# A change to a kernel

A Trainium2 kernel in raw Bass. Each change is traced through the code before it is run; then its result is given, and at the end why.

## The inputs

From the reference program:

~~~python
D_MODEL = 1024
BATCH = 1
SEQ = 512
DEPTH = 1
A_HEADS = 8
A_HEAD_DIM = 64
A_WIDTH = A_HEADS * A_HEAD_DIM
DILATED_PATTERNS = ((128, 1), (512, 4), (2048, 16))
BAND_BLOCK = 128
REL_BUCKETS = 32
REL_MAX_DIST = 2048
M_HEADS = 8
M_NOPE = 64
M_ROPE = 32
M_V = 64
M_Q_LORA = 768
M_KV_LORA = 256
M_WIDTH = M_HEADS * M_V
ROPE_THETA = 10000.0
Q_BLOCK = 128
D_FF = -(-8 * D_MODEL // (3 * 256)) * 256
N_MOD = 6
EPS = 1e-6
NEG_INF = -1e30
IN_SIZES = (3 * A_WIDTH, M_Q_LORA, M_KV_LORA, M_ROPE, D_MODEL, D_MODEL)
IN_WIDTH = 3 * A_WIDTH + M_Q_LORA + M_KV_LORA + M_ROPE + 2 * D_MODEL
IN_SPLIT_POINTS = (3 * A_WIDTH,
                   3 * A_WIDTH + M_Q_LORA,
                   3 * A_WIDTH + M_Q_LORA + M_KV_LORA,
                   3 * A_WIDTH + M_Q_LORA + M_KV_LORA + M_ROPE,
                   3 * A_WIDTH + M_Q_LORA + M_KV_LORA + M_ROPE + D_MODEL)
DEPTH_2 = 2
GRID_W = 64
CTX_LEN = 256
MIX_WIDTH = D_MODEL
FOURIER_WIDTH = MIX_WIDTH // 4
F_OFF = 0
def setup_inputs(seed=0):
    out = dict(first_inputs(seed))
    for name, value in second_inputs(seed + 1).items():
        if name != "x":
            out[name + "_2"] = value
    return out
def setup_inputs(seed=0):
    import zlib
    import numpy as np
    out = dict(_drawn_inputs(seed))
    spreads = {}
    factors = {'rel_bias': 3.728,
     'b_ada': 2.903,
     'g_mix': 8.0,
     'g_q_lora': 8.0,
     'g_kv_lora': 8.0,
     'g_ffn': 3.269,
     'ctx_2': 4.459,
     'norm1_g_2': 8.0,
     'norm2_g_2': 6.864,
     'q_norm_g_2': 8.0,
     'k_norm_g_2': 8.0}
    for name, (base, spread) in spreads.items():
        noise = np.random.default_rng([zlib.crc32(name.encode()), seed]).standard_normal(out[name].shape)
        drawn = base * np.exp(spread * noise) if base else spread * noise
        out[name] = __import__('jax').numpy.asarray(drawn.astype(out[name].dtype))
    for name, factor in factors.items():
        out[name] = (out[name] * factor).astype(out[name].dtype)
    return out
~~~

## The kernel

This version passes the check below. Parts that the changes do not touch are left out, as marked.

~~~python
from contextlib import ExitStack
import numpy as np
import concourse.bass as bass
from concourse import mybir
NCONST = 11
P = 128
D = 1024
DC = D // P
T, TC = 512, 4
C, CC = 256, 2
A = T + C
AC = TC + CC
EPS = 1e-6
NEG = -1e30
HA, HD = 8, 64
HM, NOPE, ROPE, MV = 8, 64, 32, 64
# ... lines 17 to 22 left out
LAYERS = 2
HQ, HKV, HB = 4, 2, 128
NE = 16
CAPX, CAPC = 2 * T // NE, 2 * C // NE
# ... lines 27 to 33 left out
AX = mybir.AxisListType.X
# ... lines 35 to 56 left out
        self.slots, self.at, self.pos = slots, {}, 0
        self.used = [0] * slots
        self.body = None
    def add(self, stage, n=1):
        for i in range(n):
            s = self.pos % self.slots
            self.at[(stage, i)] = [s, self.used[s], 0]
            if self.body is not None:
                self.body.append((stage, i))
            self.used[s] += 1
            self.pos += 1
# ... lines 68 to 71 left out
        self.body, self.before = [], list(self.used)
# ... lines 73 to 81 left out
SET = {"x": dict(n=CAPX, parts=P // CAPX, w=D * CAPX // P, tok=T, tc=TC, t0=0, at=0),
       "c": dict(n=CAPC, parts=P // CAPC, w=D * CAPC // P, tok=C, tc=CC, t0=TC, at=T)}
def plan():
    b, r = Ring(BANKS), Ring(SLOTS)
    def side(stage, t):
        for s in SIDE_AT.get((stage, t), ()):
            n, j = SIDE[s]
            if j == 0 and n > 0:
# ... lines 90 to 101 stand in the diff
    for t in range(2):
        r.add(("va", t)); b.add(("va", t), TC); side("va", t)
    def attn(tag, heads, qi, segs, kc):
        b.add((tag, "S", 0), qi * segs)
        for h in range(heads):
            if h + 1 < heads:
                b.add((tag, "S", h + 1), qi * segs)
            b.add((tag, "T", h), kc)
            b.add((tag, "O", h))
# ... lines 111 to 139 left out
    for i in range(LAYERS):
        sets = SETS[i]
# ... lines 142 to 154 left out
        for s in sets:
            nk = A if s == "x" else C
            attn((i, s), HQ, SET[s]["tc"], 2 if s == "x" else 1, nk // P)
        for t in range(4):
            r.add((i, "out", t)); b.add((i, "out", t), 2 * len(sets))
# ... lines 160 to 166 stand in the diff
            b.at[((i, "ht"), k)] = b.next_step()
        b.add((i, "posT"))
        def gather(e):
# ... lines 170 to 201 left out
def constants():
# ... lines 203 to 211 left out
    count = (delta >= 0) * ((delta <= 128) * 1 + (delta % 4 == 0) * 1 + (delta % 16 == 0) * 1)
# ... lines 213 to 231 left out
    row, col = (n // 64).astype(np.float32), (n % 64).astype(np.float32)
# ... lines 233 to 250 left out
        for m, at in ((T, 0), (C, T)):
# ... lines 252 to 257 left out
def build(nc, I, out):
    bank_plan, ring_plan = plan()
    with ExitStack() as ctx:
# ... lines 261 to 267 left out
        HT = sb("HT", [P, DC, A])
        WN = 22016
        W = sb("W", [P, WN])
        acc = sb("acc", [P, 2, D])
        inv = sb("inv", [P, 512])
        ident, ones = sb("ident", [P, P]), sb("ones", [P, 512])
# ... lines 274 to 278 left out
        wr = sb("wr", [P, LAYERS, DC, NE])
# ... lines 280 to 286 left out
        stat = sb("stat", [P, 6, 2, TC])
        freq = sb("freq", [P, 2])
        relT = sb("relT", [P, HA])
        rev_dram = nc.dram_tensor("rev_bias", (HA, RL), F32).ap()
        full = [sem(f"bank_full{i}") for i in range(BANKS)]
# ... lines 292 to 301 stand in the diff
        class Counts:
            def __init__(self, own=None):
                self.own, self.n = own, 0
                self.seen, self.it, self.per, self.given = {}, None, {}, {}
            def grown(self, value, per):
                return value if self.it is None else self.it * per + value
            def next(self, name, k=1):
                self.seen[name] = self.seen.get(name, 0) + k
                return S[name], self.grown(self.seen[name], self.per.get(name, 0))
            def stepped(self):
                self.n += 1
                return S[self.own]
            def steps(self):
                return S[self.own], self.grown(self.n, self.per.get(self.own, 0))
# ... lines 316 to 332 left out
            def bank(self, stage, i=0):
                return ps[bank_plan.at[(stage, i)][0]]
            def fills(self, stage, i=0):
                return full[bank_plan.at[(stage, i)][0]]
            def freed(self, stage, i=0):
                return free[bank_plan.at[(stage, i)][0]]
            def full(self, stage, i=0):
                s, u, per = bank_plan.at[(stage, i)]
                return full[s], self.grown(u + 1, per)
            def read(self, stage, i=0, before=False, after=0):
                s, u, per = bank_plan.at[(stage, i)]
                v = u + 1 - (per if before else 0) + (per * (after - 1) if after else 0)
                assert v > 0
                return free[s], self.grown(v, per)
            def free(self, stage, i=0, after=()):
                s, u, per = bank_plan.at[(stage, i)]
                want = {s: (u, per)}
                for stage2, i2, before in after:
                    s2, u2, per2 = bank_plan.at[(stage2, i2)]
                    u2 += 1 - (per2 if before else 0)
                    want[s2] = (max(u2, want.get(s2, (0, 0))[0]), per2)
                return [(free[s2], self.grown(u2, per2)) for s2, (u2, per2) in want.items() if u2 > 0]
# ... lines 355 to 364 left out
            def spent(self, stage, i=0):
                s, u, per = ring_plan.at[(stage, i)]
                return used[s], self.grown(u + 1, per)
# ... lines 368 to 371 left out
        QKA, VA = wv(4096, 8, T), wv(8192, TC, 512)
        QM, KM, VM = wv(4096, HM, T), wv(8192, HM, T), wv(12288, TC, 512)
        CQ, CKV = wv(14336, 6, T), wv(17408, 2, T)
        P1 = wv(14336, 8, 512)
        PT1 = wv(18432, 4, 512)
        MB = wv(20480, 2, 512)
        MASK = MB[:, 0:1, :]
# ... lines 379 to 384 left out
        ctok = W[:, 4096:4096 + 2 * D].rearrange("p (t d) -> p t d", d=D)
# ... lines 386 to 388 left out
        RTMP = wv(19456, 2, T)
# ... lines 390 to 392 left out
        QKB = wv(3072, 6, A)
# ... lines 394 to 401 left out
        P2 = wv(9216, 2 * TC, A)
        PT2 = wv(15360, AC, 512)
        HTOK = wv(0, AC, D)
        LG = wv(6144, AC, NE)
# ... lines 406 to 409 left out
        AT = W[0:NE, 6656:6656 + A]
        MK = W[0:NE, 7424:7424 + A]
        RK = W[0:NE, 8192:8192 + A]
        at = 9472
# ... lines 414 to 429 left out
        def _(sp):
            me = Counts()
            def put(stage, i, src, dst):
                for tile_used, count in me.vacant(stage, i):
                    sp.wait_ge(tile_used, count)
                sp.dma_start(dst(me.slot(stage, i)), src).then_inc(me.landed(stage, i)[0], 16)
# ... lines 436 to 438 left out
            def rows(w, k0, c0=0, n=D):
                return w[k0 * P:(k0 + 2) * P, c0:c0 + n].rearrange("(k p) n -> p k n", p=P), \
                    (lambda t: t[:, 0:2 * n].rearrange("p (k n) -> p k n", k=2))
            def side(stage, t):
                for s in SIDE_AT.get((stage, t), ()):
                    n, j = SIDE[s]
                    blk, v, _ = VECTORS[n]
# ... lines 446 to 451 stand in the diff
            w_in = I["w_in"][0]
            for t in range(4):
# ... lines 454 to 500 left out
            for t in range(TC):
                sp.wait_ge(*me.next("fin_ready", 1))
                sp.dma_start(out[0, t * P:(t + 1) * P, :], HTOK[:, t, :]).then_inc(S["out_stored"], 16)
            sp.wait_ge(S["out_stored"], 16 * TC)
        @block.gpsimd
        def _(pool):
            me = Counts()
            k = 0
            pool.wait_ge(S["rows_loaded"], 16 * (len(ROWS) + 1))
# ... lines 510 to 516 stand in the diff
                             (wp[:, 0], I["w_pool_2"][0].rearrange("(g h) c d -> (h c) g d", h=2)),
                             (wp[:, 1], I["w_pool_2"][1].rearrange("(g h) c d -> (h c) g d", h=2)),
                             (wr[:, 0], I["w_router_2"][0].rearrange("(k p) n -> p k n", p=P)),
                             (wr[:, 1], I["w_router_2"][1].rearrange("(k p) n -> p k n", p=P))):
                pool.dma_start(dst, src).then_inc(S["consts_loaded"], 16)
                k += 1
            assert k == NCONST
            pool.wait_ge(*me.next("rev_ready"))
            pool.dma_start(rev_dram, REV).then_inc(S["rev_stored"], 16)
            pool.wait_ge(S["rev_stored"], 16)
            for h in range(HA):
                if h >= 2:
                    pool.wait_ge(S["smax_ready"], TC * (h - 1))
                src = bass.AP(rev_dram.tensor, h * RL, [[1, P], [1, 512]])
                pool.dma_start(MB[:, h % 2, :], src).then_inc(S[f"bias_loaded{h % 2}"], 16)
            pool.wait_ge(S["smax_ready"], TC * HA)
            pool.dma_start(MASK[:, 0, :], I["causal"]).then_inc(S["mask_loaded"], 16)
            pool.wait_ge(S["merged"], 1)
            pool.dma_start(rope[:, :, :].rearrange("p a b -> p (a b)"), I["axial"]).then_inc(S["axial_loaded"], 16)
# ... lines 536 to 543 left out
        def _(act):
# ... lines 545 to 547 left out
            for name, n in ROWS:
                src = I[name]
                dst = prow[r % P:r % P + n, r // P, :]
                act.dma_start(dst, src).then_inc(S["rows_loaded"], 16)
                r += n
            act.dma_start(POSI[NOPE:QK, :], I["positions"].to_broadcast([ROPE, T])).then_inc(S["pos_loaded"], 16)
            act.dma_start(relT[0:BUCKETS, :], I["rel_bias"].rearrange("h b -> b h"),
                          allow_slow_non_contiguous=True).then_inc(S["pos_loaded"], 16)
            def norm(*streams):
# ... lines 557 to 560 left out
                for n, cnt, src, sq, iv, b, dst, stands in streams:
                    act.wait_ge(*me.next("ms_ready"))
                    act.activation(iv, iv, ACT.Sqrt).then_inc(S["inv_ready"], 1)
                for n, cnt, src, sq, iv, b, dst, stands in streams:
                    if b is not None:
# ... lines 566 to 589 stand in the diff
                        exps(h + 1)
                    for kc in range(kc_n):
                        q0 = P * kc if causal else 0
                        act.wait_ge(*me.full((tag, "T", h), kc))
                        b = me.bank((tag, "T", h), kc)
                        act.activation(ptbuf[:, kc, q0:P * qi_n], b[:, q0:P * qi_n], ACT.Copy).then_inc(
                            me.freed((tag, "T", h), kc), 1)
            act.wait_ge(*me.next("pcol_ready"))
# ... lines 598 to 600 left out
            for c in range(DC):
                act.wait_ge(*me.full("xin", 2 * c))
                b = me.bank("xin", 2 * c)
                act.activation(XC[:, c, 0:T], b[:, :], ACT.Copy).then_inc(me.freed("xin", 2 * c), 1)
                act.wait_ge(*me.full("xin", 2 * c + 1))
                b = me.bank("xin", 2 * c + 1)
                act.activation(XC[:, c, T:A], b[:, 0:C], ACT.Copy).then_inc(me.freed("xin", 2 * c + 1), 1)
# ... lines 608 to 611 left out
            act.wait_ge(*me.next("ang_ready"))
            act.activation(rope[NOPE:QK, 1, :], ANG[NOPE:QK, 2, :], ACT.Sin).then_inc(S["sincos_ready"], 1)
            act.wait_ge(*me.next("ang_ready"))
# ... lines 615 to 620 left out
            for t in range(4):
                for j in range(2):
                    act.wait_ge(*me.full(("uq", t), j))
                    b = me.bank(("uq", t), j)
# ... lines 625 to 631 stand in the diff
                        act.wait_ge(*me.next("merged"))
                    for k in range(2):
                        act.wait_ge(*me.full(("merge", t), 4 * j + 2 * k + 1))
# ... lines 635 to 637 left out
            act.wait_ge(*me.next("merged"))
# ... lines 639 to 648 left out
            for i in range(LAYERS):
# ... lines 650 to 659 left out
                for t in (2, 3, 4):
                    for k in range(in_banks(i, t)):
                        ch, a0, n = next(units)
# ... lines 663 to 683 left out
                for s in sets:
                    n, a0 = SET[s]["tok"], SET[s]["at"]
                    for k in range(SET[s]["tc"]):
                        act.wait_ge(*me.full((i, "f1", s), k))
                        b = me.bank((i, "f1", s), k)
                        act.activation(UB[:, k, :], b[:, :], ACT.Copy).then_inc(me.freed((i, "f1", s), k), 1)
                    for f in range(2):
                        act.wait_ge(*me.full((i, "f2", s), f))
                        b = me.bank((i, "f2", s), f)
                        act.activation(FR[:, f, a0:a0 + n], b[:, 0:n], ACT.Copy).then_inc(me.freed((i, "f2", s), f), 1)
                    for f in range(2):
                        act.wait_ge(*me.full((i, "f3", s), f))
                        b = me.bank((i, "f3", s), f)
                        act.activation(HT[:, f, a0:a0 + n], b[:, 0:n], ACT.Copy).then_inc(me.freed((i, "f3", s), f), 1)
                for s in sets:
                    attn((i, s), HQ, SET[s]["tc"], A if s == "x" else C, (A if s == "x" else C) // P, P2, PT2, False,
                         float(np.float32(HB ** -0.5)))
                out_of = lambda c, k: me.read((i, "out", c // 2), len(sets) * (c % 2) + k)
                streams = [(T, DC, x1, lambda c: SQX[:, c, 0:T], inv[:, :], lambda c: mod2[:, i, 0, 3, c:c + 1], hx,
                            lambda c: out_of(c, 0)),
# ... lines 704 to 709 stand in the diff
                act.activation(lg, lg, ACT.Exp).then_inc(S["ex_ready"], 1)
                for k in range(2 * na):
                    act.wait_ge(*me.full((i, "ht"), k))
                    b = me.bank((i, "ht"), k)
                    act.activation(HTOK[:, k // 2, 512 * (k % 2):512 * (k % 2) + 512], b[:, :], ACT.Copy).then_inc(
                        me.freed((i, "ht"), k), 1)
                def turn(e, par):
                    for s in sets:
# ... lines 718 to 720 left out
                        act.activation(E["XS" + s][:, par * w:(par + 1) * w], b[:, 0:w], ACT.Copy).then_inc(
# ... lines 722 to 747 left out
        def _(dve):
# ... lines 749 to 783 left out
            def ada(stage, j_tile, j, csets):
                dve.wait_ge(*me.landed(stage, j_tile))
                tile = me.slot(stage, j_tile).rearrange("p (k n) -> p k n", k=2)
                for kk in range(2):
                    kc = 2 * j + kk
                    for s, c0 in enumerate(csets):
                        col = cond[:, c0 + kc:c0 + kc + 1]
                        if kc == 0:
                            ins = v.tensor_scalar(acc[:, s, :], tile[:, kk, :], col, None, ALU.mult)
                        else:
                            dve.wait_ge(*me.steps())
                            ins = v.scalar_tensor_tensor(acc[:, s, :], tile[:, kk, :], col, acc[:, s, :],
# ... lines 796 to 858 left out
            for dst, turn_, shift in ((2, 0.0, 0.0), (3, 0.25, float(np.pi / 2))):
# ... lines 860 to 872 left out
                v.scalar_tensor_tensor(ANG[R_, dst, :], ANG[R_, 1, :], -C3, ANG[R_, dst, :],
                                                ALU.mult, ALU.add).then_inc(me.stepped(), 1)
                dve.wait_ge(*me.steps())
                v.tensor_scalar(ANG[R_, dst, :], ANG[R_, dst, :], shift, 3.1415925, ALU.add, ALU.min).then_inc(me.stepped(), 1)
                dve.wait_ge(*me.steps())
                v.tensor_scalar(ANG[R_, dst, :], ANG[R_, dst, :], -3.1415925, None, ALU.max)\
                    .then_inc(S["ang_ready"], 1)
            dve.wait_ge(*me.next("sincos_ready", 2))
            v.tensor_scalar(rope[R_, 1, :], rope[R_, 1, :], freq[R_, 1:2], None, ALU.mult).then_inc(me.stepped(), 1)
            for t in range(4):
                for j in range(2):
                    dve.wait_ge(*me.full(("qk", t), j))
                    b = me.bank(("qk", t), j)
                    ins = v.tensor_scalar(QKA[:, 2 * t + j, :], b[:, :], HD ** -0.5, None, ALU.mult) if t < 2 \
                        else v.tensor_copy(QKA[:, 2 * t + j, :], b[:, :])
                    ins.then_inc(me.freed(("qk", t), j), 1)
                side("qk", t)
            for t in range(2):
                for k in range(TC):
                    dve.wait_ge(*me.full(("va", t), k))
# ... lines 893 to 899 stand in the diff
                        n = P * (qi + 1) if causal else nk
                        part = lambda k: stat[:, k, h % 2, qi:qi + 1]
                        for sg in range(segs):
                            dve.wait_ge(*me.full((tag, "S", h), qi * segs + sg))
                            b = me.bank((tag, "S", h), qi * segs + sg)
                            w = min(n, 512 * sg + 512) - 512 * sg
                            if scale == 1.0:
                                v.reduce_max(part(0), b[:, 0:w], AX, negate=True).then_inc(S["smax_ready"], 1)
                            else:
                                v.reduce_max(part((3, 5)[sg]), b[:, 0:w], AX).then_inc(me.stepped(), 1)
                        if scale != 1.0:
                            dve.wait_ge(*me.steps())
                            other = part(5) if segs == 2 else part(3)
                            v.tensor_scalar(part(0), part(3), other, -scale, ALU.max, ALU.mult).then_inc(
                                S["smax_ready"], 1)
                def divide(h):
                    for qi in range(qi_n):
                        n = P * (qi + 1) if causal else nk
                        row = pbuf[:, TC * (h % 2) + qi, 0:n]
                        for sg in range(segs):
                            dve.wait_ge(*me.read((tag, "S", h), qi * segs + sg))
                        if segs == 2:
                            v.tensor_tensor(stat[:, 1, h % 2, qi:qi + 1], stat[:, 1, h % 2, qi:qi + 1],
                                            stat[:, 4, h % 2, qi:qi + 1], ALU.add).then_inc(me.stepped(), 1)
                            dve.wait_ge(*me.steps())
                        v.reciprocal(stat[:, 2, h % 2, qi:qi + 1], stat[:, 1, h % 2, qi:qi + 1]).then_inc(
                            me.stepped(), 1)
                        dve.wait_ge(*me.steps())
# ... lines 928 to 959 stand in the diff
                        rows(h + 1)
                    dve.wait_ge(*me.full((tag, "O", h)))
# ... lines 962 to 968 stand in the diff
                    dve.wait_ge(*me.full(("cq", t), j))
                    b = me.bank(("cq", t), j)
# ... lines 971 to 986 left out
            def rotate(rng, src, dst, bankname, i, n, sig):
# ... lines 988 to 994 left out
                ins = v.tensor_tensor(dst, RTMP[rng, 0, 0:n], RTMP[rng, 1, 0:n], ALU.add)
# ... lines 996 to 998 left out
                else:
                    ins.then_inc(me.signs(sig), 1)
# ... lines 1001 to 1011 left out
            for h in range(HM):
# ... lines 1013 to 1015 left out
            for k in range(TC):
                dve.wait_ge(*me.full("vm", k))
# ... lines 1018 to 1025 stand in the diff
                    for k in range(2):
                        dve.wait_ge(*me.full(("merge", t), 4 * j + 2 * k))
                        b = me.bank(("merge", t), 4 * j + 2 * k)
                        dve.wait_ge(*me.read(("merge", t), 4 * j + 2 * k + 1))
                        v.tensor_tensor(GS[:, 2 + k, :], b[:, :], GS[:, k, :], ALU.mult).then_inc(
# ... lines 1031 to 1033 left out
                    v.tensor_tensor(MERGED[:, 2 * t + j, :], GS[:, 2, :], GS[:, 3, :], ALU.add)\
                        .then_inc(S["merged"], 1)
                    dve.wait_ge(S["merged"], 2 * t + j + 1)
            def add_back(stage, i, c, gate, s):
# ... lines 1038 to 1041 left out
                v.scalar_tensor_tensor(xs, b[:, 0:o["tok"]], gate[:, c:c + 1], xs, ALU.mult, ALU.add).then_inc(
# ... lines 1043 to 1062 left out
            for i in range(LAYERS):
# ... lines 1064 to 1071 left out
                for t in (2, 3, 4):
                    for k in range(in_banks(i, t)):
                        ch, a0, n = next(units)
# ... lines 1075 to 1096 left out
                for s in sets:
                    o = SET[s]
                    n, a0 = o["tok"], o["at"]
# ... lines 1100 to 1103 left out
                    for g in range(2):
# ... lines 1105 to 1118 left out
                        dve.wait_ge(*me.steps())
                        v.tensor_tensor(d, d, invcount[:, g, a0:a0 + n], ALU.mult).then_inc(me.stepped(), 1)
                        dve.wait_ge(*me.steps())
                        v.tensor_tensor(d, d, PB[:, g, a0:a0 + n], ALU.subtract).then_inc(S["pd_ready"], 1)
                    for g in range(2):
# ... lines 1124 to 1126 left out
                        v.tensor_scalar(HT[:, 2 + g, a0:a0 + n], b[:, 0:n], pcol[:, c0:c0 + 1], None,
                                                   ALU.mult)\
                            .then_inc(me.freed((i, "pw", s), g), 1)
                for s in sets:
                    for g in range(2):
                        dve.wait_ge(*me.read((i, "pw", s), g))
                        dve.wait_ge(*me.read((i, "f3", s), g))
# ... lines 1134 to 1140 stand in the diff
                    for j in range(2):
                        for k, s in enumerate(sets):
                            add_back((i, "out", t), len(sets) * j + k, 2 * t + j, mod2[:, i, k, 2, :], s)
                norm(*[((i, "n2x"), T, DC, D, x1, lambda c: ac2[:, i, 0, 1, c:c + 1], hx, inv[:, :], "scaled"),
                       ((i, "n2c"), C, DC, D, xc, lambda c: ac2[:, i, 1, 1, c:c + 1], hc, ivc, "scaled")][:len(sets)])
                dve.wait_ge(*me.own_signs("scaled"))
                v.memset(PA[:, :, :], -1.0).then_inc(me.stepped(), 1)
                for s in sets:
# ... lines 1149 to 1160 stand in the diff
                v.tensor_tensor(LG[:, 0:na, :], LG[:, 0:na, :], bc(0), ALU.subtract).then_inc(S["lg_ready"], 1)
                dve.wait_ge(*me.next("ex_ready"))
                v.reduce_sum(L1[:, 1, 0:na], LG[:, 0:na, :], AX).then_inc(me.stepped(), 1)
                dve.wait_ge(*me.steps())
                v.reciprocal(L1[:, 2, 0:na], L1[:, 1, 0:na]).then_inc(me.stepped(), 1)
                dve.wait_ge(*me.steps())
                v.tensor_tensor(LG[:, 0:na, :], LG[:, 0:na, :], bc(2), ALU.mult).then_inc(me.stepped(), 1)
                dve.wait_ge(*me.steps())
                v.tensor_copy(PA[:, 0:NE, AC:AC + na], LG[:, 0:na, :].rearrange("p a e -> p e a"))\
                    .then_inc(S["aff_ready"], 1)
                for k, s in enumerate(sets):
                    o = SET[s]
                    a0, n = o["at"], o["tok"]
                    dve.wait_ge(*me.full((i, "aT"), k))
                    b = me.bank((i, "aT"), k)
                    v.tensor_copy(AT[:, a0:a0 + n], b[0:NE, 0:n]).then_inc(me.freed((i, "aT"), k), 1)
                    dve.wait_ge(*me.read((i, "aT"), k))
                    for _ in range(o["n"] // 8):
                        v.max(TOP, AT[:, a0:a0 + n]).then_inc(me.stepped(), 1)
# ... lines 1180 to 1269 left out
        def _(pe):
            me = Counts()
            spent = []
            def mm(o, l, r, start, stop):
                ins = nc.tensor.matmul(o, l, r, start=start, stop=stop)
                if spent and not stop:
                    ins.then_inc(me.used_up(*spent.pop(0)), 1)
                return ins
            def tr(o, src, idt, inner=False):
                ins = nc.tensor.transpose(o, src, idt)
# ... lines 1280 to 1290 left out
            def mod_mm(stage, sets):
                for bank_free, count in me.free(stage):
                    pe.wait_ge(bank_free, count)
                b = me.bank(stage)
                for s in range(sets):
                    for c in range(DC):
                        last = mm(b[:, s * DC + c:s * DC + c + 1], acc[:, s, c * P:(c + 1) * P], ones[:, 0:1],
                                  True, True)
                last.then_inc(me.fills(stage), 1)
# ... lines 1300 to 1305 left out
            def norm(stage, n, cnt, sq):
# ... lines 1307 to 1309 left out
                for c in range(cnt):
                    pe.wait_ge(*me.next("sq_ready"))
                    last = mm(b[:, 0:n], ones[:, 0:P], sq(c), c == 0, c == cnt - 1)
                last.then_inc(me.fills(stage), 1)
# ... lines 1314 to 1316 left out
            def dense(stage, t, c0, m, rhs, k=DC, width=None, o=None, fresh=None):
# ... lines 1318 to 1321 left out
                for kc in range(k):
                    if fresh is not None:
                        pe.wait_ge(*me.next(fresh))
                    r = rhs(kc)
                    oo = b[0:m, 0:width] if o is None else o(b)
# ... lines 1327 to 1335 stand in the diff
                b = me.bank("xin", 2 * c)
                for t in range(TC):
                    last = nc.tensor.transpose(b[:, t * P:(t + 1) * P], xtok[:, t, c * P:(c + 1) * P], ident[:, :])
                last.then_inc(me.fills("xin", 2 * c), 1)
                for bank_free, count in me.free("xin", 2 * c + 1):
                    pe.wait_ge(bank_free, count)
                b = me.bank("xin", 2 * c + 1)
                for t in range(CC):
                    last = nc.tensor.transpose(b[:, t * P:(t + 1) * P], ctok[:, t, c * P:(c + 1) * P], ident[:, :])
# ... lines 1345 to 1350 stand in the diff
            pe.wait_ge(S["pos_loaded"], 32)
            for k, (c0, n) in enumerate(((0, 512), (512, RL - 512))):
                for bank_free, count in me.free("rel", k):
                    pe.wait_ge(bank_free, count)
                b = me.bank("rel", k)
                mm(b[0:HA, 0:n], relT[0:BUCKETS, :], ONEHOT[:, c0:c0 + n], True, True).then_inc(me.fills("rel", k), 1)
# ... lines 1357 to 1362 left out
            for t in range(2):
                w = tile(("va", t), DC, 256)
                for k in range(TC):
                    for bank_free, count in me.free(("va", t), k):
                        pe.wait_ge(bank_free, count)
                    b = me.bank(("va", t), k)
                    for kc in range(DC):
                        last = mm(b[:, 0:256], HT[:, kc, k * P:(k + 1) * P], w[:, kc, :], kc == 0, kc == DC - 1)
# ... lines 1371 to 1377 stand in the diff
                        pe.wait_ge(S[f"bias_loaded{h % 2}"], 16 * (h // 2 + 1))
                    for qi in range(qi_n):
                        n = P * (qi + 1) if causal else nk
                        for sg in range(segs):
                            k0, k1 = 512 * sg, min(n, 512 * sg + 512)
# ... lines 1383 to 1389 stand in the diff
                scores(0)
                for h in range(heads):
                    if h + 1 < heads:
                        scores(h + 1)
                    pe.wait_ge(*me.next("p_ready", qi_n))
                    for kc in range(kc_n):
                        for bank_free, count in me.free((tag, "T", h), kc):
                            pe.wait_ge(bank_free, count)
                        b = me.bank((tag, "T", h), kc)
                        for qi in range(kc if causal else 0, qi_n):
                            last = nc.tensor.transpose(b[:, P * qi:P * qi + P],
                                                       pbuf[:, TC * (h % 2) + qi, P * kc:P * kc + P], ident[:, :])
                        last.then_inc(me.fills((tag, "T", h), kc), 1)
                    for bank_free, count in me.free((tag, "O", h)):
                        pe.wait_ge(bank_free, count)
                    b = me.bank((tag, "O", h))
                    for kc in range(kc_n):
                        q0 = P * kc if causal else 0
                        pe.wait_ge(*me.read((tag, "T", h), kc))
                        last = mm(o(b, h)[:, q0:P * qi_n], v_(h, kc), ptbuf[:, kc, q0:P * qi_n],
                                  kc == 0, kc == kc_n - 1)
                    last.then_inc(me.fills((tag, "O", h)), 1)
            def hp(h):
                return slice((h % 2) * 64, (h % 2) * 64 + 64)
# ... lines 1414 to 1453 left out
            for h in range(HM):
# ... lines 1455 to 1458 left out
                mm(b[0:QK, :], perm[0:QK, 0:QK], QM[0:QK, h, :], True, True).then_inc(me.fills("qr", h), 1)
            w = tile(("ukv", 0), 2, 1024)
            pe.wait_ge(*me.next("lat_ready", 2))
            for h in range(HM):
                dense(("kn", h), w, P * h, NOPE, lambda kc: CKV[:, kc, :], 2)
            for k in range(TC):
# ... lines 1465 to 1470 left out
                last.then_inc(me.fills("vm", k), 1)
            spent.append((("ukv", 0),))
            side("ukv", 0)
            for h in range(HM):
                pe.wait_ge(*me.read("kn", h))
            for k in range(TC):
# ... lines 1477 to 1487 stand in the diff
            for half in range(2):
                ua, ub = tile(("upa", half), 4, 512), tile(("upb", half), 4, 512)
# ... lines 1490 to 1504 left out
            pe.wait_ge(*me.next("merged", DC))
# ... lines 1506 to 1540 left out
            for i in range(LAYERS):
# ... lines 1542 to 1584 left out
                for s in sets:
                    o = SET[s]
                    n, a0, tc = o["tok"], o["at"], o["tc"]
# ... lines 1588 to 1634 left out
                for s in sets:
                    o = SET[s]
                    a0 = o["at"]
                    kb = 0 if s == "x" else T
                    attn((i, s), HQ, o["tc"], A if s == "x" else C, (A if s == "x" else C) // P, P2, PT2, False,
                         lambda h, qi, a0=a0: QKB[:, h, a0 + qi * P:a0 + (qi + 1) * P],
                         lambda h, k0, k1, kb=kb: QKB[:, HQ + h // 2, kb + k0:kb + k1],
# ... lines 1642 to 1649 left out
                for t in range(4):
                    w = tile((i, "out", t), DC, 256)
                    for j in range(2):
                        for k, s in enumerate(sets):
                            dense(((i, "out", t), len(sets) * j + k), w, P * j, P, hx if s == "x" else hc,
                                  width=SET[s]["tok"])
                    spent.append(((i, "out", t),))
                for s in sets:
# ... lines 1658 to 1675 stand in the diff
                    b = me.bank((i, "ht"), k)
                    for c in range(4):
                        last = nc.tensor.transpose(b[:, c * P:(c + 1) * P],
                                                   HT[:, 4 * (k % 2) + c, k // 2 * P:(k // 2 + 1) * P], ident[:, :])
                    last.then_inc(me.fills((i, "ht"), k), 1)
                for k in range(HT_FIRST):
                    by_tokens(k)
                pe.wait_ge(*me.next("aff_ready"))
                for j, s in enumerate(sets):
# ... lines 1685 to 1689 left out
                        last = nc.tensor.transpose(b[0:NE, k * P:(k + 1) * P], LG[:, o["t0"] + k, :], ident[:, :])
                    last.then_inc(me.fills((i, "aT"), j), 1)
# ... lines 1692 to 1833 left out
~~~

## The check

Each version is built for the chip and then run in the instruction-level simulator with its race detector on. The run must end, and the outputs must be finite and agree with the reference within bounds. A version can fail by a data race, a semaphore race, a deadlock, NaN or inf, wrong values, a read of memory that it has not written, or a refusal by the build. The simulator fills memory that was never written with NaN and refuses most reads of bytes that still belong to an earlier tile.

## Change 1, to the kernel above

~~~diff
--- before.py
+++ after.py
@@ -90,12 +90,11 @@
                 b.add(("mod", n - 1))
             r.add(("side", s))
     b.add("par", 2)
-    r.add(("ada", 0), 4)
-    b.add(("adamod", 0))
     b.add("xin", 2 * DC)
     b.add("n1")
-    r.add(("ada", 1), 4)
-    b.add(("adamod", 1))
+    for v in (0, 1):
+        r.add(("ada", v), 4)
+        b.add(("adamod", v))
     b.add("rel", 2)
     for t in range(4):
         r.add(("qk", t)); b.add(("qk", t), 2); side("qk", t)
@@ -160,7 +159,8 @@
         for s in sets:
             b.add((i, "n2" + s))
         na = AC if i == 0 else TC
-        b.add((i, "lg"), na)
+        b.add((i, "lgT"), len(sets))
+        b.add((i, "lg"))
         b.add((i, "ht"), HT_FIRST)
         b.add((i, "aT"), len(sets))
         for k in range(HT_FIRST, 2 * na):
@@ -292,10 +292,10 @@
         free = [sem(f"bank_free{i}") for i in range(BANKS)]
         loaded = [sem(f"tile_loaded{i}") for i in range(SLOTS)]
         used = [sem(f"tile_used{i}") for i in range(SLOTS)]
-        names = ("rows_loaded tok_loaded consts_loaded pos_loaded axial_loaded rev_stored bias_loaded0 "
+        names = ("rows_loaded tok_loaded ctx_loaded consts_loaded pos_loaded axial_loaded rev_stored bias_loaded0 "
                  "bias_loaded1 mask_loaded ones_ready pcol_ready cond_ready x_ready rev_ready ang_ready sincos_ready "
                  "sq_ready lat_ready ms_ready inv_ready scaled h_ready acol_ready qn_ready "
-                 "q_ready smax_ready exp_ready p_ready merged pd_ready lg_ready ex_ready aff_ready "
+                 "q_ready smax_ready p_ready merged pd_ready lg_ready ex_ready aff_ready "
                  "a_ready tok_ready sel_ready fin_ready out_stored dve_step kb_ready").split()
         S = {n: sem(n) for n in names}
         xtok = HT[:, :, :].rearrange("p c t -> p (c t)").rearrange("p (t d) -> p t d", d=D)
@@ -446,6 +446,7 @@
                     w = I["w_ada"][0] if blk == "b1" else I["ada_w_2"][blk]
                     put(("side", s), 0, *rows(w, 2 * j, v * D))
             sp.wait_ge(S["rows_loaded"], 16 * (len(ROWS) + 1))
+            sp.wait_ge(S["tok_loaded"], 16 * TC)
             for v in (0, 1):
                 for j in range(4):
                     put(("ada", v), j, *rows(I["w_ada"][0], 2 * j, v * D))
@@ -510,7 +511,7 @@
             for t in range(TC):
                 pool.dma_start(xtok[:, t, :], I["x"][0, t * P:(t + 1) * P, :]).then_inc(S["tok_loaded"], 16)
             for t in range(CC):
-                pool.dma_start(ctok[:, t, :], I["ctx_2"][0, t * P:(t + 1) * P, :]).then_inc(S["tok_loaded"], 16)
+                pool.dma_start(ctok[:, t, :], I["ctx_2"][0, t * P:(t + 1) * P, :]).then_inc(S["ctx_loaded"], 16)
             for dst, src in ((perm[:, :], I["perm1"]), (iota[:, :], I["iota"]), (flip[:, :], I["flip"]), (ONEHOT, I["onehot"]),
                              (LNC, I["lncount"]), (freq[NOPE:QK, :], I["ropecol"]),
                              (dft64[:, :], I["dft64"]),
@@ -566,24 +567,19 @@
                         for c in range(cnt):
                             act.wait_ge(*me.next("scaled"))
                             act.activation(dst(c), dst(c), ACT.Identity, bias=b(c)).then_inc(S["h_ready"], 1)
-            def attn(tag, heads, qi_n, nk, kc_n, pbuf, ptbuf, causal, scale=None):
+            def attn(tag, heads, qi_n, nk, kc_n, pbuf, ptbuf, causal, scale):
                 segs = 2 if nk > 512 else 1
                 def exps(h):
                     for qi in range(qi_n):
                         act.wait_ge(*me.next("smax_ready"))
                         n = P * (qi + 1) if causal else nk
-                        if scale is not None:
-                            for sg in range(segs):
-                                k0, k1 = 512 * sg, min(n, 512 * sg + 512)
-                                b = me.bank((tag, "S", h), qi * segs + sg)
-                                act.activation(pbuf[:, TC * (h % 2) + qi, k0:k1], b[:, 0:k1 - k0], ACT.Exp,
-                                               bias=stat[:, 0, h % 2, qi:qi + 1], scale=scale,
-                                               accum_out=stat[:, (1, 4)[sg], h % 2, qi:qi + 1]).then_inc(
-                                    me.freed((tag, "S", h), qi * segs + sg), 1)
-                            continue
-                        row = pbuf[:, TC * (h % 2) + qi, 0:n]
-                        act.activation(row, row, ACT.Exp, bias=stat[:, 0, h % 2, qi:qi + 1],
-                                       accum_out=stat[:, 1, h % 2, qi:qi + 1]).then_inc(S["exp_ready"], 1)
+                        for sg in range(segs):
+                            k0, k1 = 512 * sg, min(n, 512 * sg + 512)
+                            b = me.bank((tag, "S", h), qi * segs + sg)
+                            act.activation(pbuf[:, TC * (h % 2) + qi, k0:k1], b[:, 0:k1 - k0], ACT.Exp,
+                                           bias=stat[:, 0, h % 2, qi:qi + 1], scale=scale,
+                                           accum_out=stat[:, (1, 4)[sg], h % 2, qi:qi + 1]).then_inc(
+                                me.freed((tag, "S", h), qi * segs + sg), 1)
                 exps(0)
                 for h in range(heads):
                     if h + 1 < heads:
@@ -625,7 +621,7 @@
                     act.activation(QM[0:QK, 2 * t + j, :], b[0:QK, :], ACT.Copy,
                                               scale=float(np.float32(QK ** -0.5)))\
                         .then_inc(me.freed(("uq", t), j), 1)
-            attn("M", HM, TC, T, TC, P1, PT1, True)
+            attn("M", HM, TC, T, TC, P1, PT1, True, 1.0)
             for t in range(4):
                 for j in range(2):
                     if t or j:
@@ -704,6 +700,11 @@
                            (C, DC, xc, lambda c: SQX[:, c, T:A], ivc, lambda c: mod2[:, i, 1, 3, c:c + 1], hc,
                             lambda c: out_of(c, 1))]
                 norm(*streams[:len(sets)])
+                for j, s in enumerate(sets):
+                    a0, n = SET[s]["at"], SET[s]["tok"]
+                    act.wait_ge(*me.full((i, "lgT"), j))
+                    b = me.bank((i, "lgT"), j)
+                    act.activation(AT[:, a0:a0 + n], b[0:NE, 0:n], ACT.Copy).then_inc(me.freed((i, "lgT"), j), 1)
                 act.wait_ge(*me.next("lg_ready"))
                 na = AC if i == 0 else TC
                 lg = LG[:, 0:na, :].rearrange("p a b -> p (a b)")
@@ -893,7 +894,7 @@
                     b = me.bank(("va", t), k)
                     v.tensor_copy(VA[:, k, 256 * t:256 * t + 256], b[:, 0:256]).then_inc(me.freed(("va", t), k), 1)
                 side("va", t)
-            def attn(tag, heads, qi_n, nk, kc_n, pbuf, causal, addtile, scale, dst):
+            def attn(tag, heads, qi_n, nk, kc_n, pbuf, causal, scale, dst):
                 segs = 2 if nk > 512 else 1
                 def maxima(h):
                     for qi in range(qi_n):
@@ -928,32 +929,8 @@
                         v.tensor_scalar(row, row, stat[:, 2, h % 2, qi:qi + 1], None, ALU.mult)\
                             .then_inc(S["p_ready"], 1)
                 def rows(h):
-                    if addtile is None:
-                        maxima(h)
-                        divide(h)
-                        return
-                    for qi in range(qi_n):
-                        n = P * (qi + 1) if causal else nk
-                        row = pbuf[:, TC * (h % 2) + qi, :]
-                        for sg in range(segs):
-                            k0, k1 = 512 * sg, min(n, 512 * sg + 512)
-                            dve.wait_ge(*me.full((tag, "S", h), qi * segs + sg))
-                            b = me.bank((tag, "S", h), qi * segs + sg)
-                            ins = v.tensor_tensor(row[:, k0:k1], b[:, 0:k1 - k0],
-                                                  addtile(h)[:, 512 - n:512], ALU.add)
-                            ins.then_inc(me.freed((tag, "S", h), qi * segs + sg), 1)
-                        for sg in range(segs):
-                            dve.wait_ge(*me.read((tag, "S", h), qi * segs + sg))
-                        v.reduce_max(stat[:, 0, h % 2, qi:qi + 1], row[:, 0:n], AX, negate=True)\
-                            .then_inc(S["smax_ready"], 1)
-                    for qi in range(qi_n):
-                        n = P * (qi + 1) if causal else nk
-                        row = pbuf[:, TC * (h % 2) + qi, 0:n]
-                        dve.wait_ge(*me.next("exp_ready"))
-                        v.reciprocal(stat[:, 2, h % 2, qi:qi + 1], stat[:, 1, h % 2, qi:qi + 1]).then_inc(me.stepped(), 1)
-                        dve.wait_ge(*me.steps())
-                        v.tensor_scalar(row, row, stat[:, 2, h % 2, qi:qi + 1], None, ALU.mult)\
-                            .then_inc(S["p_ready"], 1)
+                    maxima(h)
+                    divide(h)
                 rows(0)
                 for h in range(heads):
                     if h + 1 < heads:
@@ -962,7 +939,7 @@
                     b = me.bank((tag, "O", h))
                     d, p0, pn = dst(h)
                     v.tensor_copy(d, b[p0:p0 + pn, 0:P * qi_n]).then_inc(me.freed((tag, "O", h)), 1)
-            attn("A", HA, TC, T, TC, P1, True, None, 1.0,
+            attn("A", HA, TC, T, TC, P1, True, 1.0,
                  lambda h: (OA[(h % 2) * 64:(h % 2) * 64 + 64, h // 2, :], (h % 2) * 64, 64))
             for t in range(3):
                 for j in range(2):
@@ -1018,8 +995,7 @@
                 b = me.bank("vm", k)
                 v.tensor_copy(VM[:, k, :], b[:, :]).then_inc(me.freed("vm", k), 1)
             side("ukv", 0)
-            dve.wait_ge(S["mask_loaded"], 16)
-            attn("M", HM, TC, T, TC, P1, True, lambda h: MASK[:, 0, :], None,
+            attn("M", HM, TC, T, TC, P1, True, 1.0,
                  lambda h: (OB[(h % 2) * 64:(h % 2) * 64 + 64, h // 2, :], (h % 2) * 64, 64))
             for t in range(4):
                 for j in range(2):
@@ -1134,7 +1110,7 @@
                         dve.wait_ge(*me.read((i, "f2", s), g))
                 for s in sets:
                     o = SET[s]
-                    attn((i, s), HQ, o["tc"], A if s == "x" else C, (A if s == "x" else C) // P, P2, False, None,
+                    attn((i, s), HQ, o["tc"], A if s == "x" else C, (A if s == "x" else C) // P, P2, False,
                          float(np.float32(HB ** -0.5)),
                          lambda h, a0=o["at"], n=o["tok"]: (HT[:, 4 + h, a0:a0 + n], 0, P))
                 for t in range(4):
@@ -1149,12 +1125,11 @@
                     v.memset(E["Y" + s], 0.0).then_inc(me.stepped(), 1)
                     v.memset(E["PT" + s], 0.0).then_inc(me.stepped(), 1)
                 na = AC if i == 0 else TC
-                for k in range(na):
-                    dve.wait_ge(*me.full((i, "lg"), k))
-                    b = me.bank((i, "lg"), k)
-                    v.tensor_copy(LG[:, k, :], b[:, 0:NE]).then_inc(me.freed((i, "lg"), k), 1)
-                for k in range(na):
-                    dve.wait_ge(*me.read((i, "lg"), k))
+                dve.wait_ge(*me.full((i, "lg")))
+                b = me.bank((i, "lg"))
+                v.tensor_copy(LG[:, 0:na, :], b[:, 0:na * NE].rearrange("p (a b) -> p a b", a=na)).then_inc(
+                    me.freed((i, "lg")), 1)
+                dve.wait_ge(*me.read((i, "lg")))
                 v.reduce_max(L1[:, 0, 0:na], LG[:, 0:na, :], AX).then_inc(me.stepped(), 1)
                 dve.wait_ge(*me.steps())
                 bc = lambda k: L1[:, k, 0:na].unsqueeze(2).to_broadcast([P, na, NE])
@@ -1327,9 +1302,8 @@
                     last = mm(oo, t[:, kc, c0:c0 + m], r, kc == 0, kc == k - 1)
                 last.then_inc(me.fills(*stage), 1)
                 return last
-            pe.wait_ge(*me.spent(("ada", 0), 3))
-            mod_mm(("adamod", 0), 1)
-            pe.wait_ge(S["tok_loaded"], 16 * AC)
+            pe.wait_ge(S["tok_loaded"], 16 * TC)
+            pe.wait_ge(S["ctx_loaded"], 16 * CC)
             for c in range(DC):
                 for bank_free, count in me.free("xin", 2 * c):
                     pe.wait_ge(bank_free, count)
@@ -1345,6 +1319,8 @@
                 last.then_inc(me.fills("xin", 2 * c + 1), 1)
             h1 = lambda c: HT[:, c, 0:T]
             norm("n1", T, DC, h1)
+            pe.wait_ge(*me.spent(("ada", 0), 3))
+            mod_mm(("adamod", 0), 1)
             pe.wait_ge(*me.spent(("ada", 1), 3))
             mod_mm(("adamod", 1), 1)
             pe.wait_ge(S["consts_loaded"], 16 * NCONST)
@@ -1371,7 +1347,7 @@
                     last.then_inc(me.fills(("va", t), k), 1)
                 spent.append((("va", t),))
                 side("va", t)
-            def attn(tag, heads, qi_n, nk, kc_n, pbuf, ptbuf, causal, q, k, v_, o, bias=None):
+            def attn(tag, heads, qi_n, nk, kc_n, pbuf, ptbuf, causal, q, k, v_, o, bias=None, mask=None):
                 segs = 2 if nk > 512 else 1
                 def scores(h):
                     if bias is not None:
@@ -1383,7 +1359,9 @@
                             for bank_free, count in me.free((tag, "S", h), qi * segs + sg):
                                 pe.wait_ge(bank_free, count)
                             b = me.bank((tag, "S", h), qi * segs + sg)
-                            last = mm(b[:, 0:k1 - k0], q(h, qi), k(h, k0, k1), True, bias is None)
+                            last = mm(b[:, 0:k1 - k0], q(h, qi), k(h, k0, k1), True, bias is None and mask is None)
+                            if mask is not None:
+                                last = mm(b[:, n - P:n], ident[:, :], mask, False, True)
                             if bias is not None:
                                 last = mm(b[:, 0:n], flip[:, :], bias(h)[:, 512 - n:512], False, True)
                             last.then_inc(me.fills((tag, "S", h), qi * segs + sg), 1)
@@ -1477,11 +1455,12 @@
                 pe.wait_ge(*me.read("vm", k))
             pe.wait_ge(*me.next("kb_ready"))
             pe.wait_ge(*me.next("q_ready", HM))
+            pe.wait_ge(S["mask_loaded"], 16)
             attn("M", HM, TC, T, TC, P1, PT1, True,
                  lambda h, qi: QM[0:QK, h, qi * P:(qi + 1) * P],
                  lambda h, k0, k1: KM[0:QK, h, k0:k1],
                  lambda h, kc: VM[:, kc, h * 64:h * 64 + 64],
-                 lambda b, h: b[hp(h), :])
+                 lambda b, h: b[hp(h), :], mask=MASK[:, 0, 384:512])
             for h in range(HM):
                 pe.wait_ge(*me.read(("A", "O", h)))
                 pe.wait_ge(*me.read(("M", "O", h)))
@@ -1658,18 +1637,24 @@
                     a0, n = SET[s]["at"], SET[s]["tok"]
                     norm((i, "n2" + s), n, DC, lambda c: SQX[:, c, a0:a0 + n])
                 na = AC if i == 0 else TC
-                for k in range(na):
-                    for bank_free, count in me.free((i, "lg"), k):
+                for j, s in enumerate(sets):
+                    a0, n = SET[s]["at"], SET[s]["tok"]
+                    for bank_free, count in me.free((i, "lgT"), j):
                         pe.wait_ge(bank_free, count)
-                for s in sets:
+                    b = me.bank((i, "lgT"), j)
                     for kc in range(DC):
                         pe.wait_ge(*me.next("h_ready"))
-                        for k in range(SET[s]["t0"], SET[s]["t0"] + SET[s]["tc"]):
-                            b = me.bank((i, "lg"), k)
-                            last = mm(b[:, 0:NE], HT[:, kc, k * P:(k + 1) * P], wr[:, i, kc, :],
-                                      kc == 0, kc == DC - 1)
-                            if kc == DC - 1:
-                                last.then_inc(me.fills((i, "lg"), k), 1)
+                        last = mm(b[0:NE, 0:n], wr[:, i, kc, :], HT[:, kc, a0:a0 + n], kc == 0, kc == DC - 1)
+                    last.then_inc(me.fills((i, "lgT"), j), 1)
+                for bank_free, count in me.free((i, "lg")):
+                    pe.wait_ge(bank_free, count)
+                b = me.bank((i, "lg"))
+                for j, s in enumerate(sets):
+                    pe.wait_ge(*me.read((i, "lgT"), j))
+                for k in range(na):
+                    last = nc.tensor.transpose(b[:, k * NE:(k + 1) * NE], AT[:, k * P:(k + 1) * P],
+                                               ident[0:NE, 0:NE])
+                last.then_inc(me.fills((i, "lg")), 1)
                 def by_tokens(k):
                     for bank_free, count in me.free((i, "ht"), k):
                         pe.wait_ge(bank_free, count)
~~~

### Trace

1. Hunks in order.
- plan: the `adamod` 0 bank moves behind `xin` and `n1`. Ring order stays ada 0, ada 1.
- plan: `lg` with `na` banks becomes `lgT` (one per set) plus a single `lg`.
- names: `ctx_loaded` in, `exp_ready` out.
- SP: waits `tok_loaded` 64 before the ada tiles.
- Pool: ctx loads increment `ctx_loaded`.
- ACT attn: only the PSUM-sourced Exp remains; "M" gets scale 1.0.
- ACT: copies `lgT` banks to `AT`.
- DVE attn: `addtile` goes, rows become maxima + divide, the mask wait goes, and three calls change.
- DVE: one copy of the `lg` bank into `LG`.
- PE: xin, n1, adamod 0, adamod 1.
- PE attn: `mask` operand, `mask_loaded` wait.
- PE: transposed router matmuls, then transposes back.

2. Token semaphores. Pool issues four x loads (4×16 = 64) and two ctx loads (32). PE waits `16 * TC` = 64 and `16 * CC` = 32. Each is the full total of its semaphore, so no partial count of another DMA can fill it. By the Trainium skill's DMA page only the full increment means landed data, and these are full. SP also waits for 64; Pool's loads wait only for `rows_loaded`, incremented by ACT's queue. No cycle through SP.

3. Start order on PE. Does `n1` now need something that needs `adamod` 0? PE norm waits `sq_ready` per c. Who squares? ACT's streams carry `sq` (`lambda c: SQX[:, c, 0:T]`), while DVE's norm tuples have no square operand. So squares appear to be ACT's. ACT reaches them through `pcol_ready` and the sixteen `xin` copies, whose banks PE fills before any adamod. DVE may stand at `adamod` 0 meanwhile: PE does xin, n1, then adamod 0, with nothing between from DVE that DVE gives only after that stand, except what lines 598 to 611 might wait for. Of those, 598 to 600 and 608 to 611 are left out, and so are DVE 796 to 858. On the printed lines the wait chain ends.

4. Banks there: par 0 and 1, xin 2..17, n1 18, adamod 19 and 20, if nothing is inserted. PE's issue order is the same as the plan's. `acc` is overwritten by ada 1 only after adamod 0 has been consumed; DVE must hold that wait already, in left-out lines. PE's `spent(("ada", 0), 3)` still precedes `mod_mm` 0, so `acc` is complete. `ones` and `ident` were formerly reached after that wait too; `ones_ready` exists, its waiter is in left-out lines, and `par` precedes xin.

5. Masked scores in M. h=0, qi=0: n=128. First matmul writes b[:, 0:128], start True, stop False; the second adds ident.T @ MASK[:, 0, 384:512] to b[:, 0:128]. qi=3: n=512, mask on 384:512. The removed path added causal[:, 512-n:512]: for n=512 all columns, for n=128 columns 384:512, the diagonal block. Are columns 0:384 zero? For qi=3 they are the past keys, which a causal mask must leave alone. The values agree: 1 × -1e30 plus zeros, all finite. Operands [128,128] and [128,128] in SBUF are legal.

6. Accumulation bits. start True covers 0:n and clears the bank; the second has start False on columns whose bit is set, so it adds. Nothing else is open in that bank.

7. `spent` popping: `mm` pops when stop is False. After `spent.append((("ukv", 0),))`, the M scores' first matmul now pops, earlier than the O product. The VM/KM matmuls that read the tile precede it in PE order and PE matmuls complete in order, so the release is sound. It lands on the first matmul, while `fills` lands on the mask one, with stop True and no pop.

8. Mask load. Pool waits `smax_ready` 32, then writes MB[:, 0]. Head 7 of A uses MB[:, 1], and the 32nd maximum implies head 6's bias matmuls ended. PE waits `mask_loaded` 16 before M. DVE no longer touches MASK, so its dropped wait guards nothing of its own there. Later writers over that region come after the O banks fill, which implies the mask reads finished.

9. M on ACT/DVE. maxima(0): four `reduce_max` with negate from the banks, each incrementing `smax_ready`. ACT waits it, runs Exp from PSUM into `P1[:, qi, 0:n]`, and increments freed. divide waits `me.read` of that bank, reciprocal, step wait, multiply, `p_ready`. With segs=1 the slot 4 statistic is unused. `P1` overlaps CQ/CKV (14336..18431): the first Exp follows the scores' fill, which follows every latent-reading matmul on PE. The next writer of slot h%2 is exps(h+2), after ACT has waited all `T` banks of head h. Only DVE and ACT read a bank one after the other, ordered by `smax_ready`, so there is no collision. Bank freeing moves to ACT, the pattern A already has with identical counts (4 S, 4 T, 1 O).

10. Signatures: DVE calls give P1, True, 1.0, dst for A and M, and P2, False, float, dst for layers; nine parameters, nine values. ACT's A call is in left-out lines and must pass a scale, since DVE's A divide waits on ACT freeing S. `exp_ready` has no remaining printed user.

11. Router. Set x: out b[0:16, 0:512] = wr[:, i, kc, :] [128,16] against HT[:, kc, 0:512]; 512 fp32 is exactly one bank. Set c: HT 512:768, n=256. `h_ready` is taken 8 times per set, as before. ACT gives all h for x and c in norm before its `lgT` copies, and PE needs no `lgT` release before finishing both sets, so no cycle arises.

12. `AT` is W[0:16, 6656:7424]. Older tenant QKB spans 3072..7679; its last readers are PE scores, complete before `lgT` fills. SQX's place is left out, but its PE reads (the n2 norms) precede `lgT` as well. HTOK ends at 6143 and LG at 6239, both clear of AT. DVE's memsets target PA and the E parts; E starts at 9472, PA's place is left out. DVE's later copy into AT waits `aT` full, behind PE's transposes that read AT.

13. Transposes: AT[:, k*128:...] [16,128] with ident[0:16,0:16] gives [128,16] at b[:, 16k]. k=0 gives tokens 0..127, k=3 gives 384..511, k=5 gives 640..767, i.e. ctx, matching a0=512. Layer 1 has na=4, one set, AT 0:512. PE waits both `lgT` reads first. DVE copies b[:, 0:96] viewed (a b) as [P,6,16] into LG, waits its own read, then reduces. Per-logit sums keep the same kc order.

14. Bank plan there: lgT, lg, ht, aT is the same on plan and PE. ht banks are freed by ACT after Exp, which needs `lg_ready`, which needs only `lg`; no cycle. Positions shift by 3 and 2 before the expert loop; the ring's loop handling is left out.

15. Weighing: no fault found. The riskiest new access is ACT's write to `AT` over old QKB bytes, closed by `act.wait_ge(*me.full((i, "lgT"), j))`; the mask read is closed by the `mask_loaded` wait. Residual doubt is the unseen DVE start order (a deadlock if squares hang on adamod 0) and the loop bank shift. The forecast is a pass.

Verdict before the run: it passes the check (chance of passing: 82 in 100).

### Result

The version passed the check.

## Why change 1 passed

A near version failed with a semaphore race:

~~~text
SemaphoreRace: SP (I-54) waits for semaphore $129 tok_loaded >= 48, which can be met by Pool (I-626) (incremented it to 16), Pool (I-627) (incremented it to 32), Pool (I-628) (incremented it to 48) and also by Pool (I-629) (incremented it to 64), Pool (I-630) (incremented it to 80), Pool (I-631) (incremented it to 96): on hardware the wait may pass after either.
~~~

From that version to this one:

~~~diff
--- before.py
+++ after.py
@@ -293,5 +293,5 @@
         loaded = [sem(f"tile_loaded{i}") for i in range(SLOTS)]
         used = [sem(f"tile_used{i}") for i in range(SLOTS)]
-        names = ("rows_loaded tok_loaded consts_loaded pos_loaded axial_loaded rev_stored bias_loaded0 "
+        names = ("rows_loaded tok_loaded ctx_loaded consts_loaded pos_loaded axial_loaded rev_stored bias_loaded0 "
                  "bias_loaded1 mask_loaded ones_ready pcol_ready cond_ready x_ready rev_ready ang_ready sincos_ready "
                  "sq_ready lat_ready ms_ready inv_ready scaled h_ready acol_ready qn_ready "
@@ -447,5 +447,5 @@
                     put(("side", s), 0, *rows(w, 2 * j, v * D))
             sp.wait_ge(S["rows_loaded"], 16 * (len(ROWS) + 1))
-            sp.wait_ge(S["tok_loaded"], 16 * (TC - 1))
+            sp.wait_ge(S["tok_loaded"], 16 * TC)
             for v in (0, 1):
                 for j in range(4):
@@ -512,5 +512,5 @@
                 pool.dma_start(xtok[:, t, :], I["x"][0, t * P:(t + 1) * P, :]).then_inc(S["tok_loaded"], 16)
             for t in range(CC):
-                pool.dma_start(ctok[:, t, :], I["ctx_2"][0, t * P:(t + 1) * P, :]).then_inc(S["tok_loaded"], 16)
+                pool.dma_start(ctok[:, t, :], I["ctx_2"][0, t * P:(t + 1) * P, :]).then_inc(S["ctx_loaded"], 16)
             for dst, src in ((perm[:, :], I["perm1"]), (iota[:, :], I["iota"]), (flip[:, :], I["flip"]), (ONEHOT, I["onehot"]),
                              (LNC, I["lncount"]), (freq[NOPE:QK, :], I["ropecol"]),
@@ -1303,5 +1303,6 @@
                 last.then_inc(me.fills(*stage), 1)
                 return last
-            pe.wait_ge(S["tok_loaded"], 16 * AC)
+            pe.wait_ge(S["tok_loaded"], 16 * TC)
+            pe.wait_ge(S["ctx_loaded"], 16 * CC)
             for c in range(DC):
                 for bank_free, count in me.free("xin", 2 * c):
~~~

The easiest place to break is the new SP wait `sp.wait_ge(S["tok_loaded"], 16 * TC)`, placed before the ada loads. Pool issues six token DMAs, four for x and two for the context, with no wait between them. If all six raised `tok_loaded`, a wait for less than 96 could be met by increments of different DMAs.

The near version did that. Its SP waited for `16 * (TC - 1)` = 48 on the shared semaphore, and the message lists I-626 to I-628 and "also" I-629 to I-631 as able to meet it.

Here the context loads raise `ctx_loaded`, so `tok_loaded` ends at 4 × 16 = 64, exactly what SP and PE wait for. PE also waits for `ctx_loaded` at 2 × 16 = 32, again the full total, so both sources are complete before the `xin` transposes.

The Trainium skill's DMA page gives the rule: DMAs in flight on one semaphore can fill each other's count, and only the full count means the data has landed. The message states the same for this wait. Waiting for 64 with all six DMAs still on `tok_loaded` was not run; by the same rule it would likely race as well. The kernel before the change had only the full-total wait, `16 * AC` = 96, among its printed `tok_loaded` waits.

On a chip. No chip run of this version is shown, and a pass in the simulator leaves that open.

The trace in hindsight. The forecast was right. Step 2 decided it: it counted 64 and 32, and saw that each wait asks for its semaphore's full total. Step 3 inferred from the operands that ACT does the squares, and steps 3 and 4 leaned on left-out DVE lines. Step 5 took the mask's zero columns from its meaning, step 8 the later writers of its region, and step 14 the expert loop's bank plan. The result settles the two doubts of step 15 for the simulator: no deadlock in the new start order, and no fault from the shifted banks.

To carry over. When a change adds a wait for only some of the DMAs that raise a semaphore, count every increment on it. The wait must count every increment that is ordered neither after the wait nor after the increments it counts, or the DMAs left out need their own semaphore, with each consumer of both sources ordered after both, as PE is here by waiting on both.
